# A change to a kernel

A Trainium2 kernel in raw Bass. Each change is traced through the code before it is run; then its result is given, and at the end why.

## The inputs

From the reference program:

~~~python
D_MODEL = 1024
BATCH = 1
SEQ = 256
DEPTH = 1
CHUNK = 64
N_META = 16
Q_BLOCK = 128
ROPE_THETA = 10000.0
NORM_EPS = 1e-6
NEG_INF = -1e30
FOX_HEADS = 8
FOX_HEAD_DIM = 64
DSA_HEADS = 8
Q_RANK = 256
KV_RANK = 128
QK_NOPE_DIM = 64
QK_ROPE_DIM = 32
V_HEAD_DIM = 64
IDX_HEADS = 4
IDX_HEAD_DIM = 64
IDX_ROPE_DIM = 32
IDX_TOPK_MAX = 256
N_EXPERTS = 32
TOP_K = 4
D_EXPERT = D_MODEL
SWIGLU_ALPHA = 1.702
SWIGLU_LIMIT = 7.0
EXPERT_BLOCK = 128
FOX_WIDTH = FOX_HEADS * FOX_HEAD_DIM
DSA_WIDTH = DSA_HEADS * V_HEAD_DIM
IN_SPLITS = (FOX_WIDTH, FOX_WIDTH, FOX_WIDTH, FOX_HEADS, Q_RANK, KV_RANK, QK_ROPE_DIM, IDX_HEAD_DIM, IDX_HEADS, D_MODEL, D_MODEL)
D_IN = sum(IN_SPLITS)
kernel_name = 'hybrid_fox_dsa_moe_meta_layer'
_drawn_inputs = setup_inputs
def setup_inputs(seed: int = 0) -> dict:
    key = jax.random.key(seed)
    ks = jax.random.split(key, 24)
    f32 = jnp.float32
    L = DEPTH
    def nrm(k, shape, scale):
        return jax.random.normal(k, shape, f32) * scale
    def gain(k, shape):
        return 1.0 + 0.02 * jax.random.normal(k, shape, f32)
    return {
        'x': nrm(ks[0], (BATCH, SEQ, D_MODEL), 1.0),
        'meta_tokens': nrm(ks[1], (N_META, D_MODEL), 1.0),
        'norm_mix_g': gain(ks[2], (L, D_MODEL)),
        'w_in': nrm(ks[3], (L, D_MODEL, D_IN), D_MODEL ** -0.5),
        'b_forget': nrm(ks[4], (L, FOX_HEADS), 0.1),
        'q_norm_g': gain(ks[5], (L, Q_RANK)),
        'w_uq': nrm(ks[6], (L, Q_RANK, DSA_HEADS * (QK_NOPE_DIM + QK_ROPE_DIM)), Q_RANK ** -0.5),
        'kv_norm_g': gain(ks[7], (L, KV_RANK)),
        'w_uk': nrm(ks[8], (L, DSA_HEADS, QK_NOPE_DIM, KV_RANK), KV_RANK ** -0.5),
        'w_uv': nrm(ks[9], (L, DSA_HEADS, KV_RANK, V_HEAD_DIM), KV_RANK ** -0.5),
        'w_qidx': nrm(ks[10], (L, Q_RANK, IDX_HEADS * IDX_HEAD_DIM), Q_RANK ** -0.5),
        'kidx_ln_g': gain(ks[11], (L, IDX_HEAD_DIM)),
        'kidx_ln_b': nrm(ks[12], (L, IDX_HEAD_DIM), 0.02),
        'w_branch_a': nrm(ks[13], (L, FOX_WIDTH, D_MODEL), FOX_WIDTH ** -0.5),
        'w_branch_b': nrm(ks[14], (L, DSA_WIDTH, D_MODEL), DSA_WIDTH ** -0.5),
        'w_out': nrm(ks[15], (L, D_MODEL, D_MODEL), D_MODEL ** -0.5),
        'norm_ffn_g': gain(ks[16], (L, D_MODEL)),
        'w_router': nrm(ks[17], (L, D_MODEL, N_EXPERTS), D_MODEL ** -0.5),
        'b_router': nrm(ks[18], (L, N_EXPERTS), 0.01),
        'w_gate_up': nrm(ks[19], (L, N_EXPERTS, D_MODEL, 2 * D_EXPERT), D_MODEL ** -0.5),
        'b_gate_up': nrm(ks[20], (L, N_EXPERTS, 2 * D_EXPERT), 0.01),
        'w_down': nrm(ks[21], (L, N_EXPERTS, D_EXPERT, D_MODEL), D_EXPERT ** -0.5),
        'b_down': nrm(ks[22], (L, N_EXPERTS, D_MODEL), 0.01),
        'norm_final_g': gain(ks[23], (D_MODEL,)),
    }
def setup_inputs(seed=0):
    import zlib
    import numpy as np
    out = dict(_drawn_inputs(seed))
    spreads = {}
    factors = {'kv_norm_g': 3.241, 'b_gate_up': 8.0, 'b_down': 8.0, 'norm_final_g': 2.904}
    for name, (base, spread) in spreads.items():
        noise = np.random.default_rng([zlib.crc32(name.encode()), seed]).standard_normal(out[name].shape)
        drawn = base * np.exp(spread * noise) if base else spread * noise
        out[name] = jnp.asarray(drawn.astype(out[name].dtype))
    for name, factor in factors.items():
        out[name] = (out[name] * factor).astype(out[name].dtype)
    return out
~~~

## The kernel

This version passes the check below. Parts that the changes do not touch are left out, as marked.

~~~python
import concourse.bass as bass
from concourse import mybir
from contextlib import ExitStack
P = 128
D = 1024
SEQ = 256
META = 16
KEYS = META + SEQ
CH = D // P
HEADS = 8
HD = 64
NOPE, ROPE = 64, 32
QK = NOPE + ROPE
QRANK, KVRANK = 256, 128
IH, ID = 4, 64
# ... lines 16 to 25 left out
C_QA, C_KA, C_VA, C_MID = 0, 512, 1024, 1536
MID = 8 + QRANK + KVRANK + ROPE + ID + IH
# ... lines 28 to 31 left out
TILES = [(P, META), (P, META + P), (META, 0)]
WIDTH = [META + P, META + 2 * P]
K_ID, K_LT, K_ONE, K_FM, K_CM, K_IOTA, K_COS, K_SIN = 0, 128, 256, 384, 656, 928, 992, 1040
K_THR = 1088
KCOLS = 1092
SLOT = 2048
NSLOT = 8
MIX_LOADS = 24
GU_ROWS = 4
DN_ROWS = 2 * GU_ROWS
EWIDTH = GU_ROWS * 2 * D
ESLOT = 2 * NSLOT * SLOT // EWIDTH
GU_LOADS = CH // GU_ROWS
EXPERT_LOADS = GU_LOADS + 1
PASS_LOADS = EXPERTS * EXPERT_LOADS
# ... lines 47 to 54 left out
PIECE = 512
KEPT_FROM = (1, 2)
KEPT_PIECES = [(GU_ROWS - j) * 2 * D // PIECE for j in KEPT_FROM]
KEPT_BASE = (KEPT_PIECES[1], 0)
# ... lines 59 to 62 left out
HALVES = TURN_LOADS - GU_LOADS
LOAD_TURNS = (PASS_LOADS - ESLOT - REFILL_END) // TURN_LOADS
KEPT_LOAD = [GU_LOADS + EXPERT_LOADS * (KEPT_EXPERT + 2 * u - 1) + 1 for u in range(UNROLL)]
BIAS_TURN = KEPT_TURN + 1
LAST_READ = [("mid", 2)] * 2 + [("ka", 1), ("ka", 3), ("qa", 1), ("qa", 3)] + [("va", 2)] * 2 \
    + [("gate", 2 * m + 1) for m in range(8)] + [("ba", 3)] * 2 + [("bb", 3)] * 2 \
    + [None] * 2 + [("out", 1, 1)] * 2
V_MIX, V_FFN, V_Q, V_KV, V_ROWS = 0, 8, 16, 18, 19
LATENT = 32
def mixer_jobs():
    jobs = ["vec"]
    jobs += [("xT", 0, 0), ("xT", 0, 1), ("mid", 0), ("xT", 1, 0), ("xT", 1, 1), ("mid", 1)]
    jobs += [("xT", 2, 0), ("mid", 2), "vec2"]
# ... lines 76 to 97 left out
    jobs += [("bb", m) for m in range(4)]
    jobs += [("out", 0, 0), ("out", 0, 1), ("out", 1, 0), ("out", 1, 1)]
    jobs += [("hT", 0, 0), ("hT", 0, 1), ("hT", 1, 0), ("hT", 1, 1)]
# ... lines 101 to 107 stand in the diff
          norm_mix_g, norm_ffn_g, q_norm_g, kv_norm_g, w_router, b_router, w_gu, b_gu, w_dn, b_dn,
          norm_final_g, consts, out):
    f32, i32 = mybir.dt.float32, mybir.dt.int32
# ... lines 111 to 115 left out
    with ctx:
        def sb(name, cols, dt=f32):
            return ctx.enter_context(nc.sbuf_tensor(name, [P, cols], dt))
        def sem(name):
            return ctx.enter_context(nc.semaphore(name))
        ring = sb("ring", NSLOT * SLOT)
        kst = sb("kst", KCOLS)
        h1 = sb("h1", 2 * D)
        vT = sb("vT", V_ROWS)
# ... lines 125 to 128 left out
        st = sb("st", 64)
# ... lines 130 to 136 left out
        at = [0]
# ... lines 138 to 146 left out
        mid = take(3 * MID).rearrange("p (t n) -> p t n", t=3)
# ... lines 148 to 163 left out
        vraw = take(P)
        klng = take(ID)
        klnb = take(ID)
        at[0] = tail = 15936
# ... lines 168 to 170 left out
        xr = kcat[:, 0:CH * SEQ].rearrange("p (c k) -> p c k", c=CH)
# ... lines 172 to 175 left out
        pr = take(3 * KEYS)
# ... lines 177 to 181 left out
        more = arena[:, tail:tail + NSLOT * SLOT]
# ... lines 183 to 187 left out
        gbS = gbS.rearrange("p (c k) -> p c k", c=CH)
        qcat = qcat.rearrange("p (h k) -> p h k", h=HEADS)
        kcat = kcat.rearrange("p (h k) -> p h k", h=HEADS)
# ... lines 191 to 197 stand in the diff
        pT = [pT[:, n * 384:(n + 1) * 384] for n in range(4)]
        prm = [late[:, 512 + n * P:512 + (n + 1) * P] for n in range(2)]
        pM = [late[0:META, 1024 * n:1024 * n + 2 * SEQ].rearrange("p (u k) -> p u k", u=2) for n in range(2)]
        logf = logf.rearrange("p (a n) -> p a n", a=4)
        at[0] = 0
# ... lines 203 to 230 left out
        gT = kst[0:EXPERTS, K_LT:K_LT + 2 * P]
        yr = kst[:, K_FM:K_FM + 512]
# ... lines 233 to 236 left out
        ident = kst[:, K_ID:K_ID + P]
        ltri = kst[:, K_LT:K_LT + P]
        ones = kst[:, K_ONE:K_ONE + P]
        fmask = kst[:, K_FM:K_FM + KEYS]
        cmask = kst[:, K_CM:K_CM + KEYS]
        iota = kst[:, K_IOTA:K_IOTA + CAP]
        thr = kst[:, K_THR:K_THR + SEQ // CAP]
        cos = kst[:, K_COS:K_COS + 48].rearrange("p (t n) -> p t n", t=3)
        sin = kst[:, K_SIN:K_SIN + 48].rearrange("p (t n) -> p t n", t=3)
        psum = ctx.enter_context(nc.psum_tensor("psum", [P, 8 * 512], f32))
        bank = [psum[:, n * 512:(n + 1) * 512] for n in range(8)]
# ... lines 248 to 254 stand in the diff
        s_kst = sem("constants_loaded")
        s_bias = sem("biases_loaded")
        s_mixw = sem("small_mixer_weights_loaded")
# ... lines 258 to 262 left out
        slot_loaded = [sem(f"slot{n}_loaded") for n in range(NSLOT)]
        wide_loaded = [sem(f"wide_slot{n}_loaded") for n in range(ESLOT)]
        wide_used = [sem(f"wide_slot{n}_used") for n in range(ESLOT)]
        part_loaded = [sem(f"first_parts_of_slot{n}_loaded") for n in range(len(REFILL_PARTS))]
# ... lines 267 to 273 left out
        filled = [sem(f"bank{n}_filled") for n in range(ROT)]
        emptied = [sem(f"bank{n}_emptied") for n in range(ROT)]
# ... lines 276 to 310 left out
        s_rp = sem("router_partial_sums_ready")
        s_rc = sem("router_partial_sums_in_sbuf")
# ... lines 313 to 320 stand in the diff
        s_mask = sem("router_mask_ready")
        s_np = sem("pass_count_ready")
# ... lines 323 to 358 left out
        def job_bank(name):
            return bank[JOB[name] % ROT]
# ... lines 361 to 364 left out
        def fill_end(last, name):
            last.then_inc(filled[JOB[name] % ROT], 1)
# ... lines 367 to 370 left out
        def wait_emptied(eng, name):
            eng.wait_ge(emptied[JOB[name] % ROT], JOB[name] // ROT + 1)
        def slot_done(eng, tb, o):
            idx = GU_LOADS + o
            eng.wait_ge(wide_used[idx % ESLOT], tb * (QUARTERS * TURN_USES) + QUARTERS * (idx // ESLOT + 1))
        def cols(first, n):
            return slice(first, first + n) if isinstance(first, int) else bass.ds(first, n)
        def strided(row, c, j):
# ... lines 379 to 384 stand in the diff
        w_in_v = w_in[0].rearrange("(c p) n -> p c n", p=P)
        def load(sp, n, dst, src):
            if n >= NSLOT:
                wait_filled(sp, LAST_READ[n - NSLOT])
            sp.dma_start(dst, src).then_inc(slot_loaded[n % NSLOT], 16)
        def in_cols(sp, n, col, width):
            load(sp, n, slot(n)[:, 0:CH * width].rearrange("p (c n) -> p c n", c=CH),
                 w_in_v[:, :, col:col + width])
        def in_rows(sp, n, w, row):
            load(sp, n, slot(n).rearrange("p (k n) -> p k n", k=2),
                 w[0, row:row + 2 * P, :].rearrange("(k p) n -> p k n", p=P))
        def vector_rows(eng, dram, row, rows, loaded):
            eng.dma_start(vraw[row:row + rows, :], dram.rearrange("a (c p) -> (a c) p", p=P)).then_inc(loaded, 16)
# ... lines 398 to 411 stand in the diff
                in_cols(sp, 4 + k, C_QA + 256 * k, 256)
            for k in range(2):
                in_cols(sp, 6 + k, C_VA + 256 * k, 256)
            for k in range(4):
                in_cols(sp, 8 + k, C_GA + 256 * k, 256)
            for k in range(4):
                in_cols(sp, 12 + k, C_GB + 256 * k, 256)
# ... lines 419 to 424 left out
            def gate_up_rows(e, part):
                r = part * GU_ROWS * P
                return w_gu[0, cols(e, 1), r:r + GU_ROWS * P, :].rearrange("e (p j) n -> p (e j n)", j=GU_ROWS)
            def down_rows(e):
                return w_dn[0, cols(e, 1), :, :].rearrange("e (p j) n -> p (e j n)", j=DN_ROWS)
            def rows_of(idx_less, e0):
                m, part = divmod(idx_less, EXPERT_LOADS)
                return gate_up_rows(e0 + m, part) if part < GU_LOADS else down_rows(e0 + m - 1)
# ... lines 433 to 437 left out
            def whole_load(idx, base, e0):
                slot_free(idx, base)
                sp.dma_start(eslot(idx), rows_of(idx - GU_LOADS, e0)).then_inc(wide_loaded[idx % ESLOT], 16)
            def first_refill(base, passes):
                for n, parts in enumerate(REFILL_PARTS):
                    idx, per = ESLOT + n, QUARTERS // parts
                    for q in range(per, QUARTERS + 1, per):
                        if n == 0 and q == 1:
                            dst, src = (a[:, 0:QWIDTH].rearrange("p (h n) -> p h n", h=2)
                                        for a in (eslot(idx), rows_of(idx - GU_LOADS, 1)))
# ... lines 448 to 453 left out
                        part_of(idx, rows_of(idx - GU_LOADS, 1), q - per, q,
# ... lines 455 to 457 left out
            def last_loads(base):
                for idx in range(REFILL_END + LOAD_TURNS * TURN_LOADS, PASS_LOADS):
# ... lines 460 to 462 left out
                    rows = rows_of(idx - GU_LOADS, 1) if left else down_rows(EXPERTS - 1)
# ... lines 464 to 476 left out
            def loops_of_loads(b, base, first, last):
                with sp.Fori(first, last) as j:
# ... lines 479 to 517 left out
            def kept_pieces(n0, n1, u):
                col = KEPT_FROM[u] * 2 * D + PIECE * (n0 - KEPT_BASE[u])
                sp.dma_start(arena[:, kept_at[n0]:kept_at[n0] + PIECE * (n1 - n0)],
                             gate_up_rows(KEPT_EXPERT + 2 * u, 1)[:, col:col + PIECE * (n1 - n0)]).then_inc(s_kept, 16)
# ... lines 522 to 559 left out
            for n, col in enumerate(OUT_COLS):
                sp.wait_ge(s_fin, n + 1)
                sp.dma_start(out[0, 0:P, col], fin[:, 0, col]).then_inc(s_out, 16)
            sp.wait_ge(s_out, 64)
        @block.gpsimd
        def _(pool):
            nc.gpsimd.memset(st[:], 1.0).then_inc(s_clear, 1)
            nc.gpsimd.memset(mid[:, 2, :], 0.0).then_inc(s_clear, 1)
            nc.gpsimd.memset(late[:, 512:512 + 2 * P], 0.0).then_inc(s_clear, 1)
            vector_rows(pool, q_norm_g, LATENT, 2, s_vec2)
            vector_rows(pool, kv_norm_g, LATENT + V_KV - V_Q, 1, s_vec2)
            pool.wait_ge(slot_loaded[1], 16)
            for dst, src in ((bfor, b_forget), (klng, kln_g), (klnb, kln_b), (brt, b_router)):
                pool.dma_start(dst[:], src.broadcast_to([P, dst.shape[1]])).then_inc(s_late, 16)
            pool.dma_start(kst[:, P:KCOLS], consts[:, P:KCOLS]).then_inc(s_kst, 16)
# ... lines 575 to 580 left out
            pool.dma_start(wr[:].rearrange("p (b n) -> p b n", b=GU_LOADS),
                           w_router[0].rearrange("(b p j) e -> p b (j e)", p=P, j=GU_ROWS)).then_inc(s_wr, 16)
            for t in range(2):
                for n in range(2):
                    wait_filled(pool, ("xT", t, n))
            pool.wait_ge(s_clear, 3)
            nc.gpsimd.memset(qaT[HD:HD + 1, :, :], 1.0).then_inc(s_clear, 1)
            wait_emptied(pool, "FT")
            for h in range(HEADS):
# ... lines 590 to 598 stand in the diff
                sc.wait_ge(s_x[t], 16)
                src = h1[:, t * D:(t + 1) * D] if t < 2 else xs[0:META, 2 * D:3 * D]
                sc.activation(qtok[0:rows, 0, :], src, ACT.Square, accum_out=st[0:rows, t:t + 1]).then_inc(s_ss, 1)
# ... lines 602 to 612 left out
            for t in range(2):
                sc.wait_ge(s_xri, t + 1)
                wait_filled(sc, ("mid", t))
                empty_end(sc.activation(mid[:, t, :], job_bank(("mid", t))[:, 0:MID], ACT.Copy,
                                        scale=st[:, 3 + t:4 + t]), ("mid", t))
            sc.wait_ge(s_clear, 2)
            strips_out(("mid", 2), mid, MID // 4)
# ... lines 620 to 626 left out
            for t in range(3):
                wait_emptied(sc, ("mid", t))
            for t in range(2):
                sc.activation(rel[:, 0, 0:QRANK], mid[:, t, M_CQ:M_CQ + QRANK], ACT.Square,
                              accum_out=st[:, 8 + t:9 + t]).then_inc(s_mss, 1)
                sc.wait_ge(s_mss, t + 1)
            for t in range(3):
                sc.activation(rel[:, 0, 0:KVRANK], mid[:, t, M_CKV:M_CKV + KVRANK], ACT.Square,
# ... lines 635 to 653 left out
            def index_relu(n):
                t, h = divmod(n, IH)
# ... lines 656 to 683 left out
            def output_tile(n):
                sc.wait_ge(s_pv, 2 * n + 2)
                dst = (oaT if n < 2 else obT)[:, 2 * (n % 2):2 * (n % 2) + 2, :]
                sc.activation(dst, bank[6 + n % 2].rearrange("p (c k) -> p c k", c=2), ACT.Copy).then_inc(s_on, 1)
# ... lines 688 to 731 left out
            def pick_out(x, home, dst=pickgT):
                sc.wait_ge(s_pgf, x + 1)
                sc.activation(dst[0:CAP, :], bank[home][0:CAP, 0:2 * P], ACT.Copy)
                sc.activation(dst[CAP:2 * CAP, :], bank[home][0:CAP, 0:2 * P], ACT.Copy).then_inc(s_pgt, 1)
            def down_out(tb, o, home):
                slot_done(sc, tb, o)
                sc.activation(yr, bank[home], ACT.Copy).then_inc(s_y, 1)
# ... lines 739 to 755 left out
            with sc.Fori(0, n_pass) as b:
# ... lines 757 to 770 left out
                sc.activation(gT, bank[1][0:EXPERTS, 0:2 * P], ACT.Copy).then_inc(s_gT, 1)
# ... lines 772 to 788 left out
            for n, col in enumerate(OUT_COLS):
                sc.activation(fin[:, 1, col], fin[:, 1, col], ACT.Copy, scale=st[:, 31:32]).then_inc(s_fin1, 1)
                sc.wait_ge(s_fin1, n + 1)
                sc.dma_start(out[0, P:2 * P, col], fin[:, 1, col]).then_inc(s_out, 16)
        @block.vector
        def _(dve):
            v = nc.vector
            chain = [0]
            def link(ins):
                chain[0] += 1
                ins.then_inc(s_dch, 1)
                dve.wait_ge(s_dch, chain[0])
            def scaled(dst, src, vec, cols):
                return v.tensor_tensor(dst, src, vec.unsqueeze(2).broadcast_to([P] + cols), ALU.mult)
            def rope4(dst1, dst2, x1, x2, c, s, tmp):
# ... lines 804 to 807 left out
                link(v.tensor_tensor(d_, x2, c, ALU.mult))
                v.tensor_tensor(dst1, a, b_, ALU.subtract)
                return v.tensor_tensor(dst2, c_, d_, ALU.add)
            def input_scale(t):
                rows = TILES[t][0]
# ... lines 813 to 819 left out
                link(ins)
                meta_rows = xs[0:rows, t * D:(t + 1) * D]
                v.tensor_scalar(meta_rows, meta_rows, st[0:rows, 3 + t:4 + t], None, ALU.mult).then_inc(s_xs, 1)
            def input_features(t):
                rows, col = TILES[t]
                for n in range(2 if t < 2 else 1):
                    name = ("xT", t, n)
# ... lines 827 to 829 left out
                    dst = xr[:, 4 * n:4 * n + cs, t * P:(t + 1) * P] if t < 2 else xnT[:, :, col:col + rows]
                    empty_end(scaled(dst, src,
                                     vT[:, V_MIX + 4 * n:V_MIX + 4 * n + cs], [cs, rows]), name)
            def scaled_features(t):
                rows, col = TILES[t]
                wait_emptied(dve, ("xT", t, 1))
                dve.wait_ge(s_rb, t + 1)
                v.tensor_tensor(xnT[:, :, col:col + rows], xr[:, :, t * P:(t + 1) * P],
                                bank[7 - t][:, 0:P].unsqueeze(1).broadcast_to([P, CH, P]), ALU.mult).then_inc(s_xn, 1)
# ... lines 839 to 846 stand in the diff
            for t in (1, 2):
                input_scale(t)
# ... lines 849 to 851 left out
            for t in range(3):
                wait_emptied(dve, ("mid", t))
            z = logf[:, 0, :].rearrange("p (t h) -> p t h", t=3)
# ... lines 855 to 860 stand in the diff
            kc = kk[:, :, 0:ID]
            link(v.tensor_reduce(st[:, 32:35], ki, AX.X, ALU.add))
            link(v.tensor_scalar(st[:, 32:35], st[:, 32:35], 1.0 / ID, None, ALU.mult))
            link(v.tensor_tensor(kc, ki, st[:, 32:35].unsqueeze(2).broadcast_to([P, 3, ID]), ALU.subtract))
            sqv = sq[:, 0:3 * ID].rearrange("p (t n) -> p t n", t=3)
            link(v.tensor_tensor(sqv, kc, kc, ALU.mult))
            link(v.tensor_reduce(st[:, 13:16], sqv, AX.X, ALU.add))
# ... lines 868 to 875 left out
            link(v.reciprocal(st[:, 8:16], st[:, 8:16]))
            for t in range(2):
                ins = v.tensor_scalar(mid[:, t, M_CQ:M_CQ + QRANK], mid[:, t, M_CQ:M_CQ + QRANK],
                                      st[:, 8 + t:9 + t], None, ALU.mult)
            ins.then_inc(s_cqn, 1)
            for t in range(3):
                ins = v.tensor_scalar(mid[:, t, M_CKV:M_CKV + KVRANK], mid[:, t, M_CKV:M_CKV + KVRANK],
                                      st[:, 10 + t:11 + t], None, ALU.mult)
            ins.then_inc(s_ckn, 1)
            link(v.tensor_tensor(kc, kc, st[:, 13:16].unsqueeze(2).broadcast_to([P, 3, ID]), ALU.mult))
            link(v.tensor_tensor(kc, kc, klng[:].unsqueeze(1).broadcast_to([P, 3, ID]), ALU.mult))
            link(v.tensor_tensor(kc, kc, klnb[:].unsqueeze(1).broadcast_to([P, 3, ID]), ALU.add))
            link(v.tensor_copy(kk[:, :, ID:ID + ROPE], mid[:, :, M_KR:M_KR + ROPE]))
            dve.wait_ge(s_kst, 16)
            dve.wait_ge(s_idn, 16)
            v.tensor_tensor(lte, ltri, ident, ALU.add).then_inc(s_lte, 1)
# ... lines 892 to 897 left out
            empty_end(scaled(cqT, job_bank(("cqT", 0))[:].rearrange("p (c k) -> p c k", c=2),
                             vT[:, V_Q:V_Q + 2], [2, SEQ]), ("cqT", 0))
            wait_filled(dve, ("ckvT", 0))
            empty_end(v.tensor_scalar(ckvT, job_bank(("ckvT", 0))[:, 0:KEYS], vT[:, V_KV:V_KV + 1], None,
# ... lines 902 to 924 left out
            for t in range(2):
                w = WIDTH[t]
                for h in range(IH):
# ... lines 928 to 930 left out
                    ins = v.scalar_tensor_tensor(isc[:, t, 0:w], rel[:, n % 3, 0:w],
                                                 mid[:, t, M_IW + h:M_IW + h + 1], base, ALU.mult, ALU.add)
# ... lines 933 to 950 left out
                    ins = v.tensor_tensor_reduce(out=sm[:, i % 3, 0:w], in0=job_bank(("S", i))[:, 0:w],
                                                 in1=mask, scale=-scale, scalar=3e38, op0=ALU.add,
                                                 op1=ALU.min, accum_out=st[:, 16 + i % 3:17 + i % 3])
# ... lines 954 to 997 left out
            def pick_tile(t, col):
                return v.tensor_tensor(pick[:, t, :].rearrange("p (e j) -> p e j", e=2),
                                       iota.unsqueeze(1).broadcast_to([P, 2, CAP]),
                                       rk3[:, t, col].unsqueeze(2).broadcast_to([P, 2, CAP]), ALU.is_equal)
            def pick_pair(col):
                pick_tile(0, col)
                return pick_tile(1, col)
            def gathered_first(n):
                dve.wait_ge(s_gath, n * 2 + 1)
                for k in range(2):
                    scaled(xg[:, 2 * k:2 * k + 2, :], bank[0][:, 256 * k:256 * (k + 1)].rearrange("p (c j) -> p c j", c=2),
                           vT[:, V_FFN + 2 * k:V_FFN + 2 * k + 2], [2, P]).then_inc(s_xg if k else s_xg0, 1)
            def gathered(n, first=0):
                for k in range(first, 2):
                    dve.wait_ge(s_gath, n * 2 + (k + 1))
                    scaled(xg[:, 4 * k:4 * k + 4, :], bank[k].rearrange("p (c j) -> p c j", c=4),
                           vT[:, V_FFN + 4 * k:V_FFN + 4 * k + 4], [4, P]).then_inc(s_xg, 1)
# ... lines 1015 to 1023 left out
            def features_out(t, n):
# ... lines 1025 to 1027 left out
                empty_end(scaled(hT[:, 4 * n:4 * n + 4, t * P:(t + 1) * P], src,
                                 vT[:, V_FFN + 4 * n:V_FFN + 4 * n + 4], [4, P]), name)
# ... lines 1030 to 1036 left out
            def partial_sums_out(t):
                dve.wait_ge(s_rp, t + 1)
                v.tensor_copy(parts[t], bank[7 - t][:, 256:256 + P]).then_inc(s_rc, 1)
            def choose(t):
                dve.wait_ge(s_rt, t + 1)
                link(v.scalar_tensor_tensor(lg[:, t, :], bank[7 - t][:, 0:EXPERTS], st[:, 22 + t:23 + t],
                                            brt[:], ALU.mult, ALU.add))
                link(v.max(st[:, 40:48], lg[:, t, :]))
                link(v.match_replace(wk[:, 32 * t:32 * t + 32], st[:, 36:44], lg[:, t, :], TAKEN))
# ... lines 1046 to 1049 left out
            def rank_tile(t):
                dve.wait_ge(s_rank, t + 1)
                v.scalar_tensor_tensor(rk3[:, t, 0:EXPERTS], bank[7][:, 64 + 32 * t:96 + 32 * t], RANK0,
                                       msk[:, 32 * t:32 * t + 32], ALU.add, ALU.mult).then_inc(s_rkt, 1)
                dve.wait_ge(s_rkt, t + 1)
# ... lines 1055 to 1062 stand in the diff
            add_projected(1, 0)
            features_out(0, 1)
            row_scale(0)
# ... lines 1066 to 1069 left out
            rank_tile(0)
            features_out(1, 1)
            row_scale(1)
# ... lines 1073 to 1079 stand in the diff
            v.tensor_copy(npi[:], st[:, 49:50]).then_inc(s_np, 1)
            dve.wait_ge(s_np, 1)
            n_pass = dve.value_load(npi[0:1, 0:1], min_val=1, max_val=SEQ // CAP)
# ... lines 1083 to 1095 left out
            def expert_steps(first):
                step = [0]
                def mlink(ins):
                    step[0] += 1
                    ins.then_inc(s_moe, 1)
                    dve.wait_ge(s_moe, first + step[0])
# ... lines 1102 to 1130 left out
            def add_rows(x):
                for t in range(2):
                    dve.wait_ge(s_sc, x * 2 + (t + 1))
                    half = h1[:, t * D:(t + 1) * D]
                    v.tensor_tensor(half, half, banks(4 + 2 * t, 6 + 2 * t), ALU.add).then_inc(s_acc[t], 1)
                for t in range(2):
                    dve.wait_ge(s_acc[t], x + 1)
            def add_last_rows(x, b):
                for t in range(2):
                    for n in range(2):
# ... lines 1141 to 1145 left out
                        ins = v.tensor_tensor(part, part, bank[4 + 2 * t + n], ALU.add)
# ... lines 1147 to 1168 left out
            with dve.Fori(0, n_pass) as b:
# ... lines 1170 to 1183 left out
                for t in range(2):
                    dve.wait_ge(s_bm, b * 2 + (t + 1))
                    half = h1[:, t * D:(t + 1) * D]
                    v.tensor_tensor(half, half, banks(4 + 2 * t, 6 + 2 * t), ALU.add).then_inc(s_ba[t], 1)
# ... lines 1188 to 1207 left out
            for col in OUT_COLS:
                v.scalar_tensor_tensor(fin[:, 0, col], h1[:, col], st[:, 30:31], gfin[:, col],
                                       ALU.mult, ALU.mult).then_inc(s_fin, 1)
        @block.tensor
        def _(pe):
            mm = nc.tensor.matmul
            tr = nc.tensor.transpose
            def loaded(n):
                pe.wait_ge(slot_loaded[n % NSLOT], 16 * (n // NSLOT + 1))
            def used(last, n):
                last.then_inc(wide_used[n % ESLOT], 1)
            def win(n, width=256):
# ... lines 1220 to 1234 stand in the diff
                    pe.wait_ge(s_x[t], 16)
                else:
                    pe.wait_ge(s_xs, 1)
                tokens = h1 if t < 2 else xs
                for n in range(2 if t < 2 else 1):
                    name = ("xT", t, n)
                    fill_begin(pe, name)
                    for c in range(4 if t < 2 else CH):
                        ins = tr(job_bank(name)[:, c * rows:(c + 1) * rows],
# ... lines 1244 to 1280 stand in the diff
                for c in range(chunks):
                    for j in range(4):
                        lhs = xnT[:, c, 0:META] if chunks > 1 else ckvT[:, 0:META]
                        ins = mm(job_bank(name)[32 * j:32 * j + META, 0:width], lhs, weight(j, c),
                                 start=c == 0, stop=c == chunks - 1)
# ... lines 1286 to 1295 stand in the diff
                fill_begin(pe, name)
                loaded(s)
                for c in range(CH):
                    ins = mm(job_bank(name)[:, 0:width], win(s)[:, c, k * P:(k + 1) * P],
                             xnT[:, c, cols:cols + width], start=c == 0, stop=c == CH - 1)
                fill_end(ins, name)
# ... lines 1302 to 1308 left out
            for c in range(2):
                for t in range(2):
                    ins = tr(job_bank(name)[:, c * SEQ + t * P:c * SEQ + (t + 1) * P],
                             mid[:, t, M_CQ + c * P:M_CQ + (c + 1) * P], ident)
            fill_end(ins, name)
# ... lines 1314 to 1316 left out
            for t, (rows, col) in enumerate(TILES):
                ins = tr(job_bank(name)[:, col:col + rows], mid[0:rows, t, M_CKV:M_CKV + KVRANK],
                         ident[0:rows, 0:rows])
            fill_end(ins, name)
# ... lines 1321 to 1325 left out
            for k in range(4):
                ins = tr(job_bank("ukT")[:, k * P:(k + 1) * P], wuk[:, k * P:(k + 1) * P], ident)
            fill_end(ins, "ukT")
# ... lines 1329 to 1331 left out
            for t, (rows, col) in enumerate(TILES):
                ins = tr(job_bank(name)[0:QK, col:col + rows], kk[0:rows, t, :], ident[0:rows, 0:rows])
            fill_end(ins, name)
# ... lines 1335 to 1339 left out
            for t, (rows, col) in ((2, TILES[2]), (0, TILES[0]), (1, TILES[1])):
# ... lines 1341 to 1345 left out
                for n, (a, b_) in enumerate(terms):
                    ins = mm(FT[0:HEADS, col:col + rows], a, b_, start=n == 0, stop=n == len(terms) - 1)
            fill_end(ins, "FT")
            wait_emptied(pe, ("cqT", 0))
            for t in range(2):
                for n in range(2):
                    name = ("q", t, n)
                    fill_begin(pe, name)
                    for c in range(2):
                        ins = mm(job_bank(name)[:], cqT[:, c, t * P:(t + 1) * P],
                                 wq[:, c, n * 512:(n + 1) * 512], start=c == 0, stop=c == 1)
                    fill_end(ins, name)
            def index_queries(t):
# ... lines 1359 to 1361 left out
                for k in range(IH // 2):
                    ins = tr(job_bank(name)[:, k * P:(k + 1) * P],
                             qtok[:, t, 768 + 2 * k * ID:768 + 2 * (k + 1) * ID], ident)
                fill_end(ins, name)
# ... lines 1366 to 1370 left out
            def index_dots(t):
                wait_emptied(pe, ("qiT", t))
                for h in range(IH):
                    name = ("dots", t, h)
                    fill_begin(pe, name)
                    half = slice(h % 2 * ID, (h % 2 + 1) * ID)
# ... lines 1377 to 1388 left out
            def fox_values(t):
                name = ("va", t)
                rows, col = TILES[t]
# ... lines 1392 to 1527 left out
            def route(t, n):
                wait_emptied(pe, ("hT", t, n))
                wrv = wr[:].rearrange("p (c e) -> p c e", c=CH)
                for g in range(4):
                    c = 4 * n + g
                    ins = mm(bank[7 - t][32 * g:32 * g + EXPERTS, 256:256 + P], wrv[:, c, :],
# ... lines 1534 to 1536 left out
            def route_sum(t):
                pe.wait_ge(s_fold, 1)
                pe.wait_ge(s_rc, t + 1)
                mm(bank[7 - t][:, 0:EXPERTS], parts[t], fold, start=True, stop=True).then_inc(s_rt, 1)
            def gather(k):
                for c in range(4):
                    for t in range(2):
                        ins = mm(bank[k][:, c * P:(c + 1) * P], hs[:, t, (4 * k + c) * P:(4 * k + c + 1) * P],
                                 pick[:, t, :], start=t == 0, stop=t == 1)
                ins.then_inc(s_gath, 1)
            def gather_first(t, k, c0=0, c1=4):
                for c in range(c0, c1):
                    ins = mm(bank[k][:, c * P:(c + 1) * P], hs[:, t, (4 * k + c) * P:(4 * k + c + 1) * P],
                             pick[:, t, :], start=t == 0 and c == 0, stop=t == 1 and c == 3)
                if t == 1 and c1 == 4:
# ... lines 1552 to 1570 left out
            def bias_features():
                for m in range(2 * CH):
                    h, c = divmod(m, CH)
                    part = slice(32 * (h + 1), 32 * (h + 1) + EXPERTS)
                    ins = tr(bank[h][:, c * EXPERTS:(c + 1) * EXPERTS], strided(braw[h], c, DN_ROWS),
                             ident[part, part])
# ... lines 1577 to 1580 left out
            rb = bank[7]
            mm(rb[:, 64:96], ltri, mk[0], start=True, stop=True)
            mm(rb[:, 96:128], ones, mk[0], start=True, stop=False).then_inc(s_rank, 1)
            def stay_warm(n):
                for _ in range(n):
                    mm(bank[1][:, 0:P], ident, ident, start=True, stop=True)
# ... lines 1587 to 1597 left out
            gather_first(0, 0, 2, 4)
            stay_warm(WARM_GAP)
            pe.wait_ge(s_mask, 2)
# ... lines 1601 to 1607 stand in the diff
            gather_first(1, 0)
            gather_first(0, 1, 2, 4)
            pe.wait_ge(s_np, 1)
# ... lines 1611 to 1613 left out
            def features(x, home):
                pe.wait_ge(s_gl, x + 1)
                for m in range(CH):
                    ins = tr(bank[home + m // 4][:, (m % 4) * P:(m % 4 + 1) * P], gl[:, m * P:(m + 1) * P], ident)
                ins.then_inc(s_tf, 1)
            def arrived(tb, o):
                idx = GU_LOADS + o
# ... lines 1621 to 1624 left out
            def first_half(o):
                left = PASS_LOADS - 1 - (TURNS - 1) * TURN_LOADS - GU_LOADS - o
                pe.wait_ge(half_loaded[left], ahead[0])
            def gate_up(tb, o, e, home, fresh, between, before_end, kept=None, ending=False,
                        first_pass_rows=None):
                for c in range(CH):
                    k, j = divmod(c, GU_ROWS)
# ... lines 1632 to 1638 left out
                    if j == (GU_ROWS // 2 if ending else 0):
                        arrived(tb, o + k)
                        if o + k == GU_LOADS - 1 and e == 1:
# ... lines 1642 to 1644 left out
                    idx = GU_LOADS + o + k
# ... lines 1646 to 1649 left out
                    for n in range(2):
                        for h in range(2):
# ... lines 1652 to 1655 left out
                            ins = mm(bank[home + n][h * CAP:(h + 1) * CAP, :], xg[:, c, e * CAP:(e + 1) * CAP],
# ... lines 1657 to 1664 left out
            def pick_rows(x, e, home=7):
                for t in range(2):
                    ins = tr(bank[home][0:CAP, t * P:(t + 1) * P], pickg[:, e, t, :], ident)
                ins.then_inc(s_pgf, 1)
            def down_chunk(c, w, first, last, home=1, rows=glu):
                for n in range(2):
                    ins = mm(bank[home][n * CAP:(n + 1) * CAP, :], rows[:, c * CAP:(c + 1) * CAP],
                             w[:, n * 512:(n + 1) * 512], start=first, stop=last)
# ... lines 1673 to 1740 left out
            def last_pair(tb, b):
# ... lines 1742 to 1744 left out
                first = PASS_LOADS - ESLOT
# ... lines 1746 to 1820 left out
def _constants(np):
# ... lines 1822 to 1830 left out
    half = ROPE // 2
    inv = (np.float32(10000.0) ** (-np.arange(half, dtype=np.float32) / np.float32(half))).astype(np.float32)
    for t, (rows, col) in enumerate(TILES):
# ... lines 1834 to 1837 left out
def kernel(**inputs):
# ... lines 1839 to 1844 left out
    for name in _INS:
        a = _np.ascontiguousarray(inputs[name])
        arrays[f"in_{name}"] = a
        aps[name] = nc.dram_tensor(f"in_{name}", a.shape, _mybir.dt.from_np(a.dtype), kind="ExternalInput").ap()
    consts = _constants(_np)
    arrays["consts"] = consts
    aps["consts"] = nc.dram_tensor("consts", consts.shape, _mybir.dt.float32, kind="ExternalInput").ap()
# ... lines 1852 to 1859 left out
~~~

## The check

Each version is built for the chip and then run in the instruction-level simulator with its race detector on. The run must end, and the outputs must be finite and agree with the reference within bounds. A version can fail by a data race, a semaphore race, a deadlock, NaN or inf, wrong values, a read of memory that it has not written, or a refusal by the build. The simulator fills memory that was never written with NaN and refuses most reads of bytes that still belong to an earlier tile.

## Change 1, to the kernel above

~~~diff
--- before.py
+++ after.py
@@ -101,7 +101,7 @@
     return jobs
 def attention_items():
     return [(b, t, 2 * pair + u) for b in range(2) for pair in range(HEADS // 2) for u in range(2) for t in range(2)]
-WARM_UP = 2
+WARM_UP = 3
 WARM_GAP = 2
 ROT = 6
 def build(nc, x, meta, w_in, b_forget, w_uq, w_uk, w_uv, w_qidx, kln_g, kln_b, w_a, w_b, w_out,
@@ -191,7 +191,7 @@
         isc = isc.rearrange("p (t k) -> p t k", t=2)
         wrk = wrk.rearrange("p (t k) -> p t k", t=2)
         selb = selb.rearrange("p (t k) -> p t k", t=2)
-        gain = pr[0:GU_LOADS, 0:GU_ROWS * P]
+        gain = pr[LATENT:LATENT + GU_LOADS, 0:GU_ROWS * P]
         pr = pr.rearrange("p (t k) -> p t k", t=3)
         sm = sm.rearrange("p (t k) -> p t k", t=3)
         rel = rel.rearrange("p (t k) -> p t k", t=3)
@@ -248,7 +248,8 @@
         def banks(a, b):
             return psum[:, a * 512:b * 512]
         s_x = [sem(f"x_tile{t}_loaded") for t in range(3)]
-        s_first = sem("first_half_of_first_weights_loaded")
+        s_pair = [sem(f"first_two_chunks_of_first_weights_in_slot{n}_loaded") for n in range(2)]
+        s_gain = sem("gain_of_experts_loaded")
         s_vec = sem("feature_vectors_loaded")
         s_vec2 = sem("latent_vectors_loaded")
         s_idn = sem("identity_loaded")
@@ -313,8 +314,6 @@
         s_fold = sem("four_identities_side_by_side_ready")
         s_rt = sem("router_products_ready")
         s_rank = sem("ranks_counted")
-        s_count = sem("rows_of_all_experts_counted")
-        s_top = sem("places_above_the_largest_logits_ready")
         s_rkt = sem("rank_table_ready")
         s_rmx = sem("router_maximum_ready")
         s_rex = sem("router_exp_ready")
@@ -379,6 +378,7 @@
             return row.rearrange("q (b p j) -> q b j p", p=P, j=j)[:, c // j, c % j, :]
         def slot(n):
             return ring[:, (n % NSLOT) * SLOT:(n % NSLOT + 1) * SLOT]
+        mid_w = [slot(n)[:, 0:CH // 2 * MID].rearrange("p (c n) -> p c n", c=CH // 2) for n in range(2)]
         def eslot(k):
             home, n = divmod(k % ESLOT, ESLOT // 2)
             return (ring if home else more)[:, n * EWIDTH:(n + 1) * EWIDTH]
@@ -398,14 +398,15 @@
         @block.sync
         def _(sp):
             sp.dma_start(h1[:, 0:D], x[0, 0:P, :]).then_inc(s_x[0], 16)
-            sp.dma_start(kst[:, 0:P], consts[:, 0:P]).then_inc(s_idn, 16)
-            first = slot(0)[:, 0:CH * (MID // 2)].rearrange("p (c n) -> p c n", c=CH)
-            half = CH // 2
-            sp.dma_start(first[:, 0:half, :], w_in_v[:, 0:half, C_MID:C_MID + MID // 2]).then_inc(s_first, 16)
+            def middle(n, c, loaded):
+                sp.dma_start(mid_w[n][:, c:c + 2, :],
+                             w_in_v[:, 4 * n + c:4 * n + c + 2, C_MID:C_MID + MID]).then_inc(loaded, 16)
+            middle(0, 0, s_pair[0])
+            middle(0, 2, slot_loaded[0])
             sp.dma_start(h1[:, D:2 * D], x[0, P:2 * P, :]).then_inc(s_x[1], 16)
-            sp.dma_start(first[:, half:CH, :], w_in_v[:, half:CH, C_MID:C_MID + MID // 2]).then_inc(slot_loaded[0], 16)
+            middle(1, 0, s_pair[1])
+            middle(1, 2, slot_loaded[1])
             sp.dma_start(xs[0:META, 2 * D:3 * D], meta).then_inc(s_x[2], 16)
-            in_cols(sp, 1, C_MID + MID // 2, MID // 2)
             for k in range(2):
                 in_cols(sp, 2 + k, C_KA + 256 * k, 256)
             for k in range(2):
@@ -590,9 +591,10 @@
                 pool.dma_start(kaT[HD:HD + 1, h, :], nF[h:h + 1, :]).then_inc(s_nf, 16)
         @block.scalar
         def _(sc):
+            sc.dma_start(kst[:, 0:P], consts[:, 0:P]).then_inc(s_idn, 16)
             vector_rows(sc, norm_mix_g, V_MIX, CH, s_vec)
             sc.dma_start(gain,
-                         norm_ffn_g.rearrange("a (c n) -> (a c) n", c=GU_LOADS)).then_inc(s_vec, 16)
+                         norm_ffn_g.rearrange("a (c n) -> (a c) n", c=GU_LOADS)).then_inc(s_gain, 16)
             sc.wait_ge(s_clear, 1)
             sc.activation(st[:, 60:61], st[:, 61:62], ACT.Sqrt)
             for t, (rows, _) in enumerate(TILES):
@@ -839,8 +841,6 @@
             dve.wait_ge(s_clear, 1)
             input_scale(0)
             wait_filled(dve, "vec")
-            v.tensor_copy(vT[:, V_FFN:V_Q].rearrange("p (b j) -> p b j", j=GU_ROWS),
-                          job_bank("vec")[:, V_FFN:V_Q].rearrange("p (j b) -> p b j", j=GU_ROWS))
             empty_end(v.tensor_copy(vT[:, 0:V_FFN], job_bank("vec")[:, 0:V_FFN]), "vec")
             wait_emptied(dve, "vec")
             input_features(0)
@@ -855,6 +855,8 @@
             v.tensor_tensor(z, mid[:, :, M_F:M_F + HEADS], bfor[:].unsqueeze(1).broadcast_to([P, 3, HEADS]),
                             ALU.add).then_inc(s_fz, 1)
             wait_filled(dve, "vec2")
+            v.tensor_copy(vT[:, V_FFN:V_Q].rearrange("p (b j) -> p b j", j=GU_ROWS),
+                          job_bank("vec2")[:, V_FFN:V_Q].rearrange("p (j b) -> p b j", j=GU_ROWS))
             empty_end(v.tensor_copy(vT[:, V_Q:V_ROWS], job_bank("vec2")[:, 0:V_ROWS - V_Q]), "vec2")
             wait_emptied(dve, "vec2")
             ki = mid[:, :, M_KI:M_KI + ID]
@@ -1055,8 +1057,7 @@
                 pick_tile(t, slice(0, 2)).then_inc(s_pick0, 1)
             v.tensor_reduce(fold, ident.rearrange("p (g e) -> p e g", g=P // EXPERTS), AX.X,
                             ALU.add).then_inc(s_fold, 1)
-            v.memset(st[:, 36:40], 3e38).then_inc(s_top, 1)
-            dve.wait_ge(s_top, 1)
+            link(v.memset(st[:, 36:40], 3e38))
             add_projected(0, 0)
             add_projected(0, 1)
             features_out(0, 0)
@@ -1073,7 +1074,7 @@
             partial_sums_out(1)
             choose(1)
             rank_tile(1)
-            dve.wait_ge(s_count, 1)
+            dve.wait_ge(s_rank, 3)
             link(v.tensor_reduce(st[:, 48:49], bank[6][:, 128:160], AX.X, ALU.max))
             link(v.tensor_tensor(st[:, 52:56], thr, st[:, 48:49].broadcast_to([P, SEQ // CAP]), ALU.is_lt))
             link(v.tensor_reduce(st[:, 49:50], st[:, 52:56], AX.X, ALU.add))
@@ -1220,15 +1221,10 @@
                 return slot(n)[:, 0:CH * width].rearrange("p (c n) -> p c n", c=CH)
             pe.wait_ge(s_clear, 2)
             for _ in range(WARM_UP):
-                mm(bank[7][:, 0:MID], mid[:, 2, 0:P], mid[:, 2, :], start=True, stop=True)
+                mm(bank[7][:, 0:MID // 2], mid[:, 2, 0:P], mid[:, 2, 0:MID // 2], start=True, stop=True)
             pe.wait_ge(s_idn, 16)
-            pe.wait_ge(s_vec, 32)
-            tr(job_bank("vec")[:, 0:V_FFN], vraw[0:V_FFN, :], ident[0:V_FFN, 0:V_FFN])
-            ffn = gain.rearrange("q (p j) -> q j p", j=GU_ROWS)
-            for j in range(GU_ROWS):
-                ins = tr(job_bank("vec")[:, V_FFN + j * GU_LOADS:V_FFN + (j + 1) * GU_LOADS], ffn[:, j, :],
-                         ident[0:GU_LOADS, 0:GU_LOADS])
-            fill_end(ins, "vec")
+            pe.wait_ge(s_vec, 16)
+            fill_end(tr(job_bank("vec")[:, 0:V_FFN], vraw[0:V_FFN, :], ident[0:V_FFN, 0:V_FFN]), "vec")
             def input_rows(t):
                 rows = TILES[t][0]
                 if t < 2:
@@ -1244,37 +1240,35 @@
                                  tokens[0:rows, t * D + (4 * n + c) * P:t * D + (4 * n + c + 1) * P],
                                  ident[0:rows, 0:rows])
                     fill_end(ins, name)
-            half = MID // 2
-            def mid_block(t, s, c0=0, c1=CH):
-                rows, col = TILES[t]
+            def mid_block(t, c0, c1):
                 name = ("mid", t)
-                if s == 0 and c0 == 0:
+                if c0 == 0:
                     fill_begin(pe, name)
-                    pe.wait_ge(s_first, 16)
                 for c in range(c0, c1):
-                    if c == CH // 2 or s == 1:
-                        loaded(s)
-                    if s == 0 and c % 4 == 0:
-                        wait_emptied(pe, ("xT", t, c // 4))
-                    ins = mm(job_bank(name)[:, s * half:(s + 1) * half], xr[:, c, t * P:(t + 1) * P],
-                             win(s, half)[:, c, :], start=c == 0, stop=c == CH - 1)
-                if s == 1 and c1 == CH:
+                    n, k = divmod(c, CH // 2)
+                    if k == 0:
+                        pe.wait_ge(s_pair[n], 16)
+                        wait_emptied(pe, ("xT", t, n))
+                    if k == 2:
+                        loaded(n)
+                    ins = mm(job_bank(name)[:, 0:MID], xr[:, c, t * P:(t + 1) * P], mid_w[n][:, k, :],
+                             start=c == 0, stop=c == CH - 1)
+                if c1 == CH:
                     fill_end(ins, name)
             def scale_along(t):
                 pe.wait_ge(s_xri, t + 1)
                 mm(bank[7 - t][:, 0:P], st[:, 3 + t:4 + t].broadcast_to([P, P]), ident, start=True,
                    stop=True).then_inc(s_rb, 1)
             input_rows(0)
-            mid_block(0, 0, 0, 4)
+            mid_block(0, 0, 4)
             input_rows(1)
-            mid_block(0, 0, 4, CH)
             scale_along(0)
-            mid_block(1, 0, 0, 6)
+            mid_block(1, 0, 3)
             scale_along(1)
             input_rows(2)
-            mid_block(1, 0, 6, CH)
-            mid_block(0, 1)
-            mid_block(1, 1)
+            mid_block(1, 3, 4)
+            mid_block(0, 4, CH)
+            mid_block(1, 4, CH)
             def meta_strips(name, width, weight):
                 fill_begin(pe, name)
                 chunks = CH if weight(0, 1) is not None else 1
@@ -1286,10 +1280,15 @@
                 fill_end(ins, name)
             q = MID // 4
             wait_emptied(pe, ("xT", 2, 0))
-            meta_strips(("mid", 2), q, lambda j, c: win(j // 2, half)[:, c, (j % 2) * q:(j % 2 + 1) * q])
+            meta_strips(("mid", 2), q, lambda j, c: mid_w[c // 4][:, c % 4, j * q:(j + 1) * q])
             n = V_ROWS - V_Q
             pe.wait_ge(s_vec2, 32)
+            pe.wait_ge(s_gain, 16)
             fill_begin(pe, "vec2")
+            ffn = gain.rearrange("q (p j) -> q j p", j=GU_ROWS)
+            for j in range(GU_ROWS):
+                tr(job_bank("vec2")[:, V_FFN + j * GU_LOADS:V_FFN + (j + 1) * GU_LOADS], ffn[:, j, :],
+                   ident[LATENT:LATENT + GU_LOADS, LATENT:LATENT + GU_LOADS])
             fill_end(tr(job_bank("vec2")[:, 0:n], vraw[LATENT:LATENT + n, :],
                         ident[LATENT:LATENT + n, LATENT:LATENT + n]), "vec2")
             def feature_major(name, s, k, cols, width):
@@ -1601,7 +1600,7 @@
             mm(rb[:, 96:128], ltri, mk[1], start=False, stop=True).then_inc(s_rank, 1)
             for t in range(2):
                 ins = mm(bank[6][:, 128:160], ones, mk[t], start=t == 0, stop=t == 1)
-            ins.then_inc(s_count, 1)
+            ins.then_inc(s_rank, 1)
             gather_first(0, 1, 0, 2)
             pe.wait_ge(s_pick0, 2)
             pe.wait_ge(s_hs, 2)
~~~

### Trace

1. Hunks in order.
- `WARM_UP` 2 to 3.
- `gain` moves to partitions `LATENT:LATENT + GU_LOADS` = 32:34 of `pr` (`GU_LOADS` = 8 // 4 = 2), 512 columns.
- `s_first` is replaced by `s_pair[0..1]` and `s_gain`; `s_count` and `s_top` are removed.
- `mid_w[n]`: slot n viewed as [128, 4, MID].
- Sync queue: the identity load leaves; four `middle` loads replace the loads of slots 0 and 1.
- Scalar queue: the identity load arrives; `gain` increments `s_gain`.
- Vector: the `V_FFN` copy moves from job "vec" to job "vec2".
- Vector: the memset of `st[:, 36:40]` goes through `link`; the `s_count` wait becomes `s_rank >= 3`.
- Tensor: narrower warm-up, "vec" waits for `s_vec >= 16`, new `mid_block` and call order, new `meta_strips` weight, `gain` transposes in "vec2", count matmul increments `s_rank`.

2. Shapes. MID = 8 + 256 + 128 + 32 + 64 + 4 = 492. `CH // 2 * MID` parses as 4 * 492 = 1968, within `SLOT` = 2048. The matmul output of 492 columns fits one bank of 512. One semaphore is added net of none: three new, three removed.

3. Loads of the middle weights. `middle(0,0)` brings chunks 0-1 into `mid_w[0][:, 0:2]` on `s_pair[0]`; `middle(0,2)` chunks 2-3 on `slot_loaded[0]`; `middle(1,0)` chunks 4-5 on `s_pair[1]`; `middle(1,2)` chunks 6-7 on `slot_loaded[1]`. In `mid_block`, c = 0 gives n = 0, k = 0 and waits `s_pair[0] >= 16`; c = 2 gives `loaded(0)`, `slot_loaded[0] >= 16`; c = 3, reached in `mid_block(1, 3, 4)`, follows the c = 2 wait of `mid_block(1, 0, 3)`; c = 4 waits `s_pair[1]`; c = 6 waits `slot_loaded[1] >= 16`; c = 7 reads `mid_w[1][:, 3]`, chunk 7. Each semaphore has one DMA before its wait. `slot_loaded[0]` and `[1]` still get 16 for their first load, so `loaded(8)` and `loaded(9)` still mean 32. Refill of both slots waits on `LAST_READ[0..1]` = `("mid", 2)`, whose `meta_strips` reads `mid_w[c // 4][:, c % 4, j*123:(j+1)*123]`, chunk c, columns up to 492. Closed.

4. Banks and the new order. Jobs: vec 0, xT00 1, xT01 2, mid0 3, xT10 4, xT11 5, mid1 6, xT20 7, mid2 8, vec2 9; modulo `ROT` = 6, mid0 is bank 3, mid1 bank 0, xT20 bank 1, mid2 bank 2, vec2 bank 3. The two open groups sit in different banks, so the `start` of mid1 leaves the bits of mid0 alone. Does the order deadlock? mid1 needs "vec" emptied, xT20 needs xT00 emptied; neither depends on a mid fill. `scale_along(0)` now comes before `wait_emptied(("xT",0,1))`; it waits only for `s_xri >= 1`. Fills per bank keep their order: bank 3 mid0 then vec2, bank 0 vec then mid1. Slot 1 is now needed in mid0's second half, as it was before `fill_end` of mid0 in the old code. No cycle appears.

5. `s_vec`. One DMA of 8 rows remains on it, `vector_rows(sc, norm_mix_g, V_MIX, CH, s_vec)`, and the wait is 16. The old value 32 counted the `gain` load, now on `s_gain`, waited at 16 before the "vec2" transposes. The identity load on the scalar queue keeps `s_idn`, waited by `pe` and `dve` at 16. All three agree.

6. The `gain` transposes. `ffn[:, j, :]` is [2, 128] starting at partition 32, and `ident[32:34, 32:34]` starts at partition 32 too; the Trainium skill, "TensorE: Matmul & The Clock Gate", requires the row tile to match the operand start at 0/32/64/96. All five transposes in "vec2" use row tile 32, so no two row tiles write bank 3 together. Columns 8:10, 10:12, 12:14, 14:16 and 0:3 are disjoint, and nothing accumulates. `fill_end` is on the last transpose; the Trainium skill, "PSUM — Partial Sum Buffer", states that matmuls start and complete in program order. Is `gain` overwritten before this later read? `pr` serves the attention, which follows on the tensor engine; whether `pr` aliases another early buffer lies in lines left out. The same columns held `gain` before, on other partitions.

7. The moved copy. It reads columns 8:16 of bank 3 after `wait_filled(dve, "vec2")` and carries no semaphore of its own; `empty_end` sits on the next vector instruction, and `wait_emptied(dve, "vec2")` follows. The same page gives the VectorE queue as strict FIFO. The pair writes disjoint columns of `vT`, 8:16 and 16:19. The first readers of `vT[:, V_FFN:...]` are `features_out` and `gathered_first`, far after that wait. The index mapping `(j b)` to `(b j)` is unchanged.

8. `link(v.memset(st[:, 36:40], 3e38))`. This is static code outside a loop; `chain[0]` rises by one with one increment of `s_dch`, and later links count on from it. The wait orders the memset before `match_replace` reads `st[:, 36:44]`, just as `s_top` did.

9. `s_rank`. The tensor engine increments it three times: `mm(rb[:, 96:128], ones, mk[0], ...)` gives 1, `mm(rb[:, 96:128], ltri, mk[1], ...)` gives 2, the last `bank[6]` matmul gives 3. Waits are 1 and 2 in `rank_tile`, and 3 before the reduce of `bank[6][:, 128:160]`. Can different increments meet one wait? All come from one engine whose matmuls complete in order, so value 3 is only the count matmul, and value 2 is only the second. No printed line increments `s_rank` inside a loop. The question closes.

10. Warm-up. Three matmuls write `bank[7][:, 0:246]` from `mid[:, 2, ...]`, zeroed behind `s_clear >= 2`. The next writer of bank 7 is `scale_along(0)` on the same engine, read behind `s_rb`. `xr[:, c, t*P:...]` reads keep their guards: xT(t,0) at c = 0, xT(t,1) at c = 4. The tensor engine's last read of `xr` still precedes `fill_end` of mid1. `pool.wait_ge(slot_loaded[1], 16)` only delays late loads and is still met by `middle(1, 2, ...)`.

11. Weighing. No printed line gives a race, an unmet wait or a wrong index. The riskiest new access is the read of `gain` at partitions 32:34 in "vec2", closed by `pe.wait_ge(s_gain, 16)`, with the result guarded by `wait_filled(dve, "vec2")`. Next is the shared `s_rank`, closed by in-order completion on one engine. The remaining doubt is aliasing of `pr` in omitted lines. The version should pass.

Verdict before the run: it passes the check (chance of passing: 82 in 100).

### Result

The version passed the check. It also gave the right result on a Trainium2 chip.

## Why change 1 passed

A near version failed with a data race:

~~~text
PsumBankConflict: PSUM bank conflict (core 0): PE WRITE(psum) and the earlier PE WRITE(psum) both use PSUM bank 3, partitions 0-31, and nothing orders them: the earlier instruction is PE instruction #82 and engine PE is only synchronized with PE instructions through #42. PSUM collision: two Tensor Engine matmuls from different row tiles (stationary operands at SBUF partitions 0 and 32, tiling mode 32x128) write the same PSUM bank quadrant (partitions 0-127 and 0-127) without ordering. The PE array runs different row tiles of one tiling mode concurrently; on trn2 this is NRT error 1004 (PSUM_COLLISION) at 4 or more fp32 columns per matmul and silently wrong sums at 1-2 columns.
[cut]
~~~

From that version to this one:

~~~diff
--- before.py
+++ after.py
@@ -192,5 +192,5 @@
         wrk = wrk.rearrange("p (t k) -> p t k", t=2)
         selb = selb.rearrange("p (t k) -> p t k", t=2)
-        gain = pr[0:GU_LOADS, 0:GU_ROWS * P]
+        gain = pr[LATENT:LATENT + GU_LOADS, 0:GU_ROWS * P]
         pr = pr.rearrange("p (t k) -> p t k", t=3)
         sm = sm.rearrange("p (t k) -> p t k", t=3)
@@ -1289,5 +1289,5 @@
             for j in range(GU_ROWS):
                 tr(job_bank("vec2")[:, V_FFN + j * GU_LOADS:V_FFN + (j + 1) * GU_LOADS], ffn[:, j, :],
-                   ident[0:GU_LOADS, 0:GU_LOADS])
+                   ident[LATENT:LATENT + GU_LOADS, LATENT:LATENT + GU_LOADS])
             fill_end(tr(job_bank("vec2")[:, 0:n], vraw[LATENT:LATENT + n, :],
                         ident[LATENT:LATENT + n, LATENT:LATENT + n]), "vec2")
~~~

The change moves the four `gain` transposes into job "vec2", the tenth job (index 9), so bank 9 % 6 = 3. There they sit directly before the transpose of `vraw[LATENT:LATENT + n, :]`, whose operands start at partition 32. All five write 128 partitions of bank 3, and no wait stands between them.

The rule comes from the Trainium skill, "PSUM — Partial Sum Buffer", and the message agrees: different row tiles of one tiling mode run concurrently and must not write one bank quadrant unordered, even at disjoint columns. Program order on the tensor engine does not separate them.

The near version kept `gain = pr[0:GU_LOADS, ...]` and `ident[0:GU_LOADS, 0:GU_LOADS]`, row tile 0. The message names bank 3 and stationary operands at partitions 0 and 32; the pair is the last `gain` transpose and the `vraw` transpose. Counting the printed matmuls and transposes from 1, #42 is the last matmul of `("mid", 0)`, the earlier job in bank 3, #47 to #78 are `meta_strips`, and #79 to #82 are the four `gain` transposes. In the original kernel these lines were safe because job "vec" held only partition-0 operands, `vraw[0:V_FFN, :]` and `gain`.

The passing version sets `gain = pr[LATENT:LATENT + GU_LOADS, 0:GU_ROWS * P]` and slices `ident[LATENT:LATENT + GU_LOADS, LATENT:LATENT + GU_LOADS]`, so all five transposes share row tile 32. The near version on a chip: not run. The message gives error 1004 at 4 or more columns and silently wrong sums at 1-2.

The trace in hindsight. Step 6 decided it: "All five transposes in "vec2" use row tile 32, so no two row tiles write bank 3 together." Step 11 credited `pe.wait_ge(s_gain, 16)` instead of the shared row tile.

Step 2 is false: "three new, three removed" counts right, three semaphores each way (`s_pair` holds two), but "One semaphore is added" is wrong; the net is zero.

Steps 4 and 6 rested on left-out lines: the body of `fill_begin`, the source of `s_xri`, and the aliasing of `pr`. The pass with the race detector on settles those doubts for this run, and the chip gave the right result.

To carry over. When a transpose or matmul moves into a PSUM bank that neighbouring tensor-engine instructions also write with no wait between them, check that all their SBUF operands, the `ident` slice included, start in the same row tile; disjoint output columns do not prevent the collision.
